# A change to a kernel

A Trainium2 kernel in Tile. Each change is traced through the code before it is run; then its result is given, and at the end why.

## The reference

~~~python
import jax, jax.numpy as jnp
from jax import lax
import numpy as np
D_MODEL = 2048
BATCH = 1
SEQ = 512
DEPTH = 1
HEAD_DIM = 128
N_Q_HEADS = 8
N_KV_HEADS = 2
Q_GROUP = N_Q_HEADS // N_KV_HEADS
ATTN_W = N_Q_HEADS * HEAD_DIM
KV_W = N_KV_HEADS * HEAD_DIM
Q_BLOCK = 128
ROPE_AXIS_DIM = HEAD_DIM // 2
ROPE_THETA = 10000.0
GRID_W = 64
CONV_W = D_MODEL // 2
CONV_K = 3
OFF_Q = 0
OFF_K = OFF_Q + ATTN_W
OFF_V = OFF_K + KV_W
OFF_CH = OFF_V + KV_W
OFF_CB = OFF_CH + CONV_W
OFF_CC = OFF_CB + CONV_W
OFF_GA = OFF_CC + CONV_W
OFF_GC = OFF_GA + D_MODEL
W_IN = OFF_GC + D_MODEL
PEER_HEADS = 8
PEER_N_KEYS = 128
PEER_N_EXPERTS = PEER_N_KEYS * PEER_N_KEYS
PEER_DK = 256
PEER_HALF = PEER_DK // 2
PEER_TOPK = 16
PEER_CHUNK = 128
PLE_DIM = 256
EPS = 1e-6
kernel_name = 'hybrid_gqa_shortconv_peer_encoder_block'
def rms_norm(x, g):
    xf = x.astype(jnp.float32)
    y = xf * lax.rsqrt(jnp.mean(xf * xf, axis=-1, keepdims=True) + EPS)
    return (y * g.astype(jnp.float32)).astype(x.dtype)
def axial_rope_tables(S):
    rows = S // GRID_W
    row = jnp.repeat(jnp.arange(rows, dtype=jnp.int32), GRID_W, total_repeat_length=S)
    col = jnp.tile(jnp.arange(GRID_W, dtype=jnp.int32), rows)
    inv = ROPE_THETA ** (-jnp.arange(0, ROPE_AXIS_DIM, 2, dtype=jnp.float32) / ROPE_AXIS_DIM)
    ang_r = row.astype(jnp.float32)[:, None] * inv[None, :]
    ang_c = col.astype(jnp.float32)[:, None] * inv[None, :]
    ang = jnp.concatenate([ang_r, ang_r, ang_c, ang_c], axis=-1)
    return jnp.cos(ang), jnp.sin(ang)
def apply_rope(x, cos, sin):
    xf = x.astype(jnp.float32)
    xs = xf.reshape(*x.shape[:-1], 2, 2, ROPE_AXIS_DIM // 2)
    rot = jnp.stack([-xs[..., 1, :], xs[..., 0, :]], axis=-2).reshape(x.shape)
    return (xf * cos[None, :, None, :] + rot * sin[None, :, None, :]).astype(x.dtype)
def block_attention(q, k, v):
    B, S = q.shape[0], q.shape[1]
    nblk = S // Q_BLOCK
    qb = q.reshape(B, nblk, Q_BLOCK, N_KV_HEADS, Q_GROUP, HEAD_DIM).transpose(1, 0, 3, 4, 2, 5)
    kt = k.transpose(0, 2, 1, 3)
    vt = v.transpose(0, 2, 1, 3)
    scale = HEAD_DIM ** -0.5
    def one_block(qblk):
        s = jnp.einsum('bkgqd,bksd->bkgqs', qblk, kt).astype(jnp.float32) * scale
        pr = jax.nn.softmax(s, axis=-1).astype(vt.dtype)
        return jnp.einsum('bkgqs,bksd->bkgqd', pr, vt)
    o = lax.map(one_block, qb)
    return o.transpose(1, 0, 4, 2, 3, 5).reshape(B, S, ATTN_W)
def short_conv(u, w):
    return lax.conv_general_dilated(
        u, w[:, None, :].astype(u.dtype), window_strides=(1,), padding=((1, 1),),
        dimension_numbers=('NWC', 'WIO', 'NWC'), feature_group_count=u.shape[-1])
def peer(h, w_q, sub_keys, u, v):
    B, S, D = h.shape
    T = B * S
    hc = h.reshape(T // PEER_CHUNK, PEER_CHUNK, D)
    def one_chunk(xc):
        q = (xc @ w_q).reshape(PEER_CHUNK, PEER_HEADS, 2, PEER_HALF)
        s = jnp.einsum('thpc,hpnc->thpn', q, sub_keys).astype(jnp.float32)
        sv, si = lax.top_k(s, PEER_TOPK)
        cand = (sv[:, :, 0, :, None] + sv[:, :, 1, None, :]).reshape(PEER_CHUNK, PEER_HEADS, PEER_TOPK * PEER_TOPK)
        cidx = (si[:, :, 0, :, None] * PEER_N_KEYS + si[:, :, 1, None, :]).reshape(PEER_CHUNK, PEER_HEADS, PEER_TOPK * PEER_TOPK)
        tv, tpos = lax.top_k(cand, PEER_TOPK)
        eidx = jnp.take_along_axis(cidx, tpos, axis=-1)
        gate = jax.nn.softmax(tv, axis=-1).astype(xc.dtype)
        a = jnp.einsum('td,thkd->thk', xc, u[eidx])
        hid = jax.nn.gelu(a, approximate=False) * gate
        return jnp.einsum('thk,thkd->td', hid, v[eidx])
    return lax.map(one_chunk, hc).reshape(B, S, D)
def setup_inputs(seed: int = 0) -> dict:
    key = jax.random.key(seed)
    ks = jax.random.split(key, 20)
    f32 = jnp.float32
    nrm = lambda k, shape, s: jax.random.normal(k, shape, f32) * s
    gain = lambda k, shape: 1.0 + 0.05 * jax.random.normal(k, shape, f32)
    return {
        'x': nrm(ks[0], (BATCH, SEQ, D_MODEL), 1.0),
        'p': nrm(ks[1], (DEPTH, BATCH, SEQ, PLE_DIM), 1.0),
        'g_mix': gain(ks[2], (DEPTH, D_MODEL)),
        'w_in': nrm(ks[3], (DEPTH, D_MODEL, W_IN), D_MODEL ** -0.5),
        'g_q': gain(ks[4], (DEPTH, HEAD_DIM)),
        'g_k': gain(ks[5], (DEPTH, HEAD_DIM)),
        'conv_w': nrm(ks[6], (DEPTH, CONV_K, CONV_W), CONV_K ** -0.5),
        'w_attn_out': nrm(ks[7], (DEPTH, ATTN_W, D_MODEL), ATTN_W ** -0.5),
        'w_conv_out': nrm(ks[8], (DEPTH, CONV_W, D_MODEL), CONV_W ** -0.5),
        'w_out': nrm(ks[9], (DEPTH, D_MODEL, D_MODEL), D_MODEL ** -0.5),
        'g_ffn': gain(ks[10], (DEPTH, D_MODEL)),
        'w_peer_q': nrm(ks[11], (DEPTH, D_MODEL, PEER_HEADS * PEER_DK), D_MODEL ** -0.5),
        'peer_sub_keys': nrm(ks[12], (DEPTH, PEER_HEADS, 2, PEER_N_KEYS, PEER_HALF), PEER_HALF ** -0.5),
        'peer_u': nrm(ks[13], (DEPTH, PEER_N_EXPERTS, D_MODEL), D_MODEL ** -0.5),
        'peer_v': nrm(ks[14], (DEPTH, PEER_N_EXPERTS, D_MODEL), PEER_HEADS ** -0.5),
        'g_ple': gain(ks[15], (DEPTH, D_MODEL)),
        'w_ple': nrm(ks[16], (DEPTH, PLE_DIM, D_MODEL), PLE_DIM ** -0.5),
        'w_ple_gate': nrm(ks[17], (DEPTH, D_MODEL, D_MODEL), D_MODEL ** -0.5),
    }
def reference(x, p, g_mix, w_in, g_q, g_k, conv_w, w_attn_out, w_conv_out, w_out,
              g_ffn, w_peer_q, peer_sub_keys, peer_u, peer_v, g_ple, w_ple, w_ple_gate):
    B, S, _ = x.shape
    cos, sin = axial_rope_tables(S)
    for i in range(DEPTH):
        h = rms_norm(x, g_mix[i])
        z = h @ w_in[i]
        q = z[..., OFF_Q:OFF_K].reshape(B, S, N_Q_HEADS, HEAD_DIM)
        k = z[..., OFF_K:OFF_V].reshape(B, S, N_KV_HEADS, HEAD_DIM)
        v = z[..., OFF_V:OFF_CH].reshape(B, S, N_KV_HEADS, HEAD_DIM)
        c_h = z[..., OFF_CH:OFF_CB]
        c_b = z[..., OFF_CB:OFF_CC]
        c_c = z[..., OFF_CC:OFF_GA]
        gate_a = z[..., OFF_GA:OFF_GC]
        gate_c = z[..., OFF_GC:W_IN]
        q = apply_rope(rms_norm(q, g_q[i]), cos, sin)
        k = apply_rope(rms_norm(k, g_k[i]), cos, sin)
        y_attn = block_attention(q, k, v) @ w_attn_out[i]
        y_conv = (c_b * short_conv(c_c * c_h, conv_w[i])) @ w_conv_out[i]
        merged = jax.nn.sigmoid(gate_a) * y_attn + jax.nn.sigmoid(gate_c) * y_conv
        x = x + merged @ w_out[i]
        x = x + peer(rms_norm(x, g_ffn[i]), w_peer_q[i], peer_sub_keys[i], peer_u[i], peer_v[i])
        x = x + (p[i] @ w_ple[i]) * jax.nn.sigmoid(rms_norm(x, g_ple[i]) @ w_ple_gate[i])
    return x
_drawn_inputs = setup_inputs
def setup_inputs(seed=0):
    import zlib
    import numpy as np
    out = dict(_drawn_inputs(seed))
    spreads = {}
    factors = {'g_q': 8.0, 'g_k': 7.56, 'g_ple': 6.606}
    for name, (base, spread) in spreads.items():
        noise = np.random.default_rng([zlib.crc32(name.encode()), seed]).standard_normal(out[name].shape)
        drawn = base * np.exp(spread * noise) if base else spread * noise
        out[name] = __import__('jax').numpy.asarray(drawn.astype(out[name].dtype))
    for name, factor in factors.items():
        out[name] = (out[name] * factor).astype(out[name].dtype)
    return out
~~~

## The kernel

This version passes the check below. Parts that the changes do not touch are left out, as marked.

~~~python
from contextlib import ExitStack
import numpy as np
import concourse.bass as bass
import concourse.tile as tile
from concourse import mybir
from concourse._compat import with_exitstack
F32 = mybir.dt.float32
F32R = mybir.dt.float32r
BF16 = mybir.dt.bfloat16
I32 = mybir.dt.int32
U32 = mybir.dt.uint32
AF = mybir.ActivationFunctionType
ALU = mybir.AluOpType
AX = mybir.AxisListType
P = 128
D = 2048
S = 512
NB = S // P
KC = D // P
HD = 128
NQ, NKV = 8, 2
ATTN_W = 1024
KV_W = 256
CONV_W = 1024
OFF_CH = ATTN_W + 2 * KV_W
OFF_CB = OFF_CH + CONV_W
OFF_CC = OFF_CB + CONV_W
OFF_GA = OFF_CC + CONV_W
OFF_GC = OFF_GA + D
W_IN = OFF_GC + D
PH = 8
TOPK = 16
PLE = 256
EPS = 1e-6
GRID_W = 64
NE = 16384
KKY = 2
WSG = 1
BGQ = 2.2
WSR = 8
BGA = 1.0
BGE = 0
LA = 24
BGV = 1.5
WSP = 8
WS0 = 4
BGF = 1.6
EV0 = 2
BG0 = 1.2
BGU = 1.33
BGP = 2.3
WSL = 0
BG1 = 2.2
BG2 = 1.5
BGD = 1.7
STEP = 2.45
VB = 7
WSH = 8
LAGC = 8
AHEAD = 3
NACT = 1
NROWS = 4
@with_exitstack
def block_kernel(ctx: ExitStack, tc: tile.TileContext, a, out):
    nc = tc.nc
    ctx.enter_context(tc.manual_schedule())
    def pool(name, bufs=1, **kw):
        return tc.tile_pool(name=name, bufs=bufs, **kw)
    cp = ctx.enter_context(pool("const"))
    wp = ctx.enter_context(pool("wts", side="right"))
    dp = ctx.enter_context(pool("dram", space=bass.MemoryType.DRAM))
    pp = ctx.enter_context(pool("psum", space=bass.MemoryType.PSUM))
    LOW, HIGH = ("b0", "b1", "b2", "b3"), ("b4", "b5", "b6", "b7")
    highs = ExitStack()
    high = [highs.enter_context(pool("psum_high", space=bass.MemoryType.PSUM))]
    every = [LOW + HIGH]
    banks_used = {}
    def bank(name, group=None):
        group = group or every[0]
# ... lines 80 to 92 stand in the diff
            while self.loaded < len(self.items):
# ... lines 94 to 100 stand in the diff
                else:
                    nc.sync.dma_start(t.rearrange("p (k n) -> p k n", k=kn), src)
                t = t.rearrange("p (k n) -> p k n", k=kn)
                kp = kn if raw else 512 // nn
                first = len(self.parts)
# ... lines 106 to 114 stand in the diff
                    h = wp.tile(sh, F32R, name="wh", tag="wh", bufs=4)
                    l = wp.tile(sh, F32R, name="wl", tag="wl", bufs=4)
                    nc.scalar.activation(h, t, AF.Copy)
                    self.turn = self.turn % 8 + self.share
                    (nc.gpsimd if self.turn >= 8 else nc.vector).tensor_sub(l, t, h.bitcast(F32))
                    self.parts[i] = ((h, l), raw)
                self.done = i + 1
        def next(self):
            self.load()
            first, kp, kn = self.halves[self.used]
            self.used += 1
            self.load()
            stream = self
            class Piece:
                def __getitem__(self, j):
                    i = first + j // kp
                    stream.split(i + AHEAD)
                    t, raw = stream.parts[i]
                    if raw:
                        return t[:, j % kp, :]
                    return t[0][:, j % kp, :], t[1][:, j % kp, :]
            return Piece()
    class Ring:
# ... lines 138 to 148 stand in the diff
    def laid(name, kn0, nn0, off=0):
        w = a[name]
        def piece(k0, kn, n0, nn):
            j, n = k0 // kn0, kn // kn0
            assert nn == nn0 and (n0 - off) % nn == 0 and n * kn0 == kn and j * kn0 == k0
            i = (n0 - off) // nn
            if n == 1:
                return w[i, j].rearrange("p (k n) -> p k n", n=nn)
            return w[i, j:j + n].rearrange("g p (k n) -> p g k n", n=nn)
        return piece
    ring = Ring()
    ws = Stream()
    wi = laid("w_in_qkv", 2, 512)
    wic = laid("w_in_conv", 8, P, OFF_CH)
    wif = laid("w_in_gates", 4, 256, OFF_GA)
    w_ao, w_co = laid("w_attn_out", 4, 256), laid("w_conv_out", 4, 256)
    w_o, w_pq = laid("w_out", 2, 512), laid("w_peer_q", 4, 256)
    w_pg, w_pl = laid("w_ple_gate", 2, 512), laid("w_ple", 2, 512)
    def cols_f(w, kt, n0, raw=False, tile_of=None):
        for k0 in range(0, kt, 4):
            ws.add(w, k0, 4, n0, 256, raw, tile_of)
    def cols_t(w, kt, n0):
        for k0 in range(0, kt, 2):
            ws.add(w, k0, 2, n0, 512)
    for first in (True, False):
        for n in range(3 if first else 2):
            cols_t(wi, KC, n * 512)
        for c in range(8):
            for off in (OFF_CH, OFF_CC, OFF_CB):
                for k0 in (0, 8):
                    ws.add(wic, k0, 8, off + P * c, P, first, ring if first else None)
        for p_ in range(8):
            r = ring if first else None
            cols_f(wif, KC, OFF_GA + 256 * p_, False, r)
            cols_f(wif, KC, OFF_GC + 256 * p_, False, r)
            cols_f(w_ao, 8, 256 * p_, False, r)
            cols_f(w_co, 8, 256 * p_, False, r)
        for n in range(4):
            cols_t(w_o, KC, n * 512)
        for h in range(PH):
            cols_f(w_pq, KC, 256 * h, first)
    def mm3(ps, ah, al, bh, bl, first, last):
        nc.tensor.matmul(ps, ah, bh, start=first, stop=False)
        nc.tensor.matmul(ps, ah, bl, start=False, stop=False)
        nc.tensor.matmul(ps, al, bh, start=False, stop=last)
    ident = cp.tile([P, P], F32, name="ident")
    nc.gpsimd.memset(ident, 0.0)
    nc.gpsimd.affine_select(out=ident, in_=ident, compare_op=ALU.not_equal, fill=1.0, base=0,
                            pattern=[[-1, P]], channel_multiplier=1)
    def bcast(src, n):
        return bass.AP(tensor=src.tensor, offset=src.offset, ap=[[0, P], [1, n]])
    def rstd_of(ss, n, scale, dst, tmp_pool, nm):
        v = tmp_pool.tile([P, n], F32, name=nm + "v", tag="nt_v")
        r = tmp_pool.tile([P, n], F32, name=nm + "r", tag="nt_r")
        q = tmp_pool.tile([P, n], F32, name=nm + "q", tag="nt_q")
        nc.vector.tensor_scalar(v, ss, scale, EPS, op0=ALU.mult, op1=ALU.add)
        nc.scalar.activation(r, v, AF.Sqrt)
        nc.vector.reciprocal(r, r)
        nc.vector.tensor_mul(q, r, r)
        nc.vector.tensor_mul(q, q, v)
        nc.vector.tensor_scalar(q, q, -0.5, 1.5, op0=ALU.mult, op1=ALU.add)
        nc.vector.tensor_mul(dst, r, q)
    sm = ctx.enter_context(pool("small"))
    def transposed(src, hT, lT, b, nm):
        get = src if callable(src) else lambda q4: src[:, q4 * 512:(q4 + 1) * 512]
        ahead = [get(0), get(1)]
        late = []
        for q4 in range(4):
            s_ = ahead.pop(0)
            ps = bank(nm, LOW + HIGH[:2])
            for j in range(4):
                nc.tensor.transpose(ps[:, j * P:(j + 1) * P], s_[:, j * P:(j + 1) * P], ident)
            if q4 + 2 < 4:
                ahead.append(get(q4 + 2))
            pv = ps.rearrange("p (j t) -> p j t", t=P)
            hs = hT[:, q4 * 4:q4 * 4 + 4, b * P:(b + 1) * P]
            nc.scalar.activation(hs, pv, AF.Copy)
            late.append((lT[:, q4 * 4:q4 * 4 + 4, b * P:(b + 1) * P], pv, hs))
# ... lines 227 to 231 left out
    def turner(srcs, gain, tile_of, group=None, keep=None):
        scaled = {}
        def scale(q4):
            if q4 < 4:
                cs_ = slice(q4 * 512, (q4 + 1) * 512)
                for i, (x, r, dst, b) in enumerate(srcs):
                    t = scaled[q4, i] = tile_of()
                    nc.vector.scalar_tensor_tensor(t, x[:, cs_], r, gain[:, cs_], op0=ALU.mult, op1=ALU.mult)
                    if keep is not None and i == 0:
                        nc.scalar.activation(keep[:, cs_], t, AF.Copy)
        def turn(q4):
# ... lines 243 to 265 left out
        turn(0)
        return turn
# ... lines 268 to 270 left out
    u_t, v_t = a["peer_u"][0], a["peer_v"][0]
    gd = dp.tile([16, P, P, 16], F32, name="gd")
    gad = dp.tile([LA - LAGC, P, TB], F32, name="gad")
    x1d = dp.tile([2, P, D], F32, name="x1d")
    x2d = dp.tile([P, D], F32, name="x2d")
    idxA, gateA, dots, rsA, gp, x2A = {}, {}, {}, {}, [], {}
    def block_tiles(p_, b):
        idxA[b] = p_.tile([P, P], I32, name=f"idx{b}")
        gateA[b] = p_.tile([P, P], F32, name=f"gateA{b}")
        dots[b] = p_.tile([P, P], F32, name=f"dots{b}")
    def rows(nm="rows"):
        return rp.tile([P, D], F32, name=nm, tag="rows", bufs=NROWS)
    tbufs = [4]
    def tmp(shape, dt=F32, nm="t1"):
        return lt.tile([P] + shape, dt, name=nm, tag="t1", bufs=tbufs[0])
# ... lines 286 to 291 left out
    class Bg:
# ... lines 293 to 296 left out
        def fill(self):
            while self.gens:
                s = getattr(self, "held", None) or next(self.gens[0], None)
                self.held = None
                if s is None:
                    self.gens.pop(0)
                elif self.out + s[0] > NROWS:
                    self.held = s
# ... lines 305 to 333 left out
    def u_steps(b, h):
        if b and h == 0:
            g = []
            def issue_h2():
                g.extend([rows("gffn1"), rows("x1")])
                nc.gpsimd.dma_start(g[0], bcast(a["g_ffn"], D))
# ... lines 340 to 386 left out
    def w_out(srcs, xts, us):
        nb = len(xts)
        ssn = sm.tile([P, nb, 4], F32, name="ssn", tag="ssn")
        for n in range(4):
            pss = [bank("wo") for _ in range(nb)]
            ns = slice(n * 512, (n + 1) * 512)
            for kt in range(8):
                w = ws.next()
                for j in range(2):
                    k = kt * 2 + j
                    for i, (h, l, t0) in enumerate(srcs):
                        mm3(pss[i], h[:, k, t0:t0 + P], l[:, k, t0:t0 + P], w[j][0], w[j][1],
# ... lines 399 to 407 left out
        rstd_of(ssr, nb, 1.0 / D, rs1, sm, "n1")
        return rs1
    def load_gffn(t):
        nc.sync.dma_start(t, bcast(a["g_ffn"], D))
# ... lines 412 to 432 left out
    class Sel:
# ... lines 434 to 438 left out
        def head(self, h, hp):
            nb, tv = self.nb, self.tv
            def t_(shape, dt, n, bufs=1):
                return lt.tile([P, nb] + shape, dt, name=n, tag=n, bufs=bufs)
# ... lines 443 to 496 left out
    def scores(h, psA, psB, sel, blk):
        qA = tmp([256], nm="qa")
        nc.scalar.activation(qA, psA[:, :256], AF.Copy)
        hp = lt.tile([P, sel.nb, 2, P], F32, name="hp", tag="hp", bufs=2)
        if psB:
            qB = lt.tile([P, 2, TB], F32, name="qb", tag="h2B", bufs=6)
# ... lines 503 to 531 left out
    def peer_q(tA, tB, sel, blk, us, before=None):
# ... lines 533 to 579 left out
    x1_0 = fp.tile([P, D], F32, name="x1_0")
# ... lines 581 to 592 left out
    def tokens_by_512(blocks, us=0, also=None, group=None):
        pss = [bank("qkv", group) for _ in blocks]
        for kt in range(8):
            w = ws.next()
            for j in range(2):
                k = kt * 2 + j
                for ps, b in zip(pss, blocks):
                    (xh, xl), t0 = h_of(b)
                    mm3(ps, xh[:, k, t0:t0 + P], xl[:, k, t0:t0 + P], w[j][0], w[j][1], k == 0, k == KC - 1)
# ... lines 602 to 605 left out
    with pool("p0", side="right") as p0:
        gmix = p0.tile([P, D], F32, name="gmix")
        xs = [x1_0] + [rows("x0") for _ in range(NB - 1)]
        for b in range(NB):
            if b:
                nc.sync.dma_start(xs[b], xv[b])
            else:
                for x in range(2):
                    cs_ = slice(x * (D // 2), (x + 1) * (D // 2))
                    nc.sync.dma_start(xs[b][:, cs_], xv[b, :, cs_])
                warm = sm.tile([P, 1], F32, name="warm", tag="rs0", bufs=4)
                nc.scalar.activation(warm, ident[:, :1], AF.Sqrt)
            if b == 0:
                nc.sync.dma_start(gmix, bcast(a["g_mix"], D))
# ... lines 620 to 628 left out
        def rms_x(b):
            sq = p0.tile([P, D], BF16, name="sq0")
            ss = sm.tile([P, 2], F32, name="ss0", bufs=2)
            rs = sm.tile([P, 1], F32, name="rs0", bufs=4)
            n = 2 if b == 0 else 1
            for x in range(n):
                cs_ = slice(x * (D // n), (x + 1) * (D // n))
# ... lines 636 to 638 left out
            rstd_of(ss[:, :1], 1, 1.0 / D, rs, sm, "n0")
            return rs
        def scale_x(b, rs, eng):
# ... lines 642 to 646 left out
            elif eng is nc.gpsimd:
# ... lines 648 to 652 left out
        def turn_x(b, hb):
            (hH, hL), t0 = h_of(b)
            transposed(hb, hH, hL, t0 // P, "tp0")
# ... lines 656 to 701 left out
    def turned(parts, dst):
        ps = bank("qkt", att_banks[0])
        n = len(parts)
        for j, t in enumerate(parts):
# ... lines 706 to 709 left out
    def att_steps(qT, nq):
        with pool("soft", side="right") as sp:
            PT, prev, avq = {}, [], []
            def finish(h, b, pr):
# ... lines 714 to 716 left out
                if b == 0:
                    PT[h] = sp.tile([P, 4, nq * P], F32, name="PT", bufs=2)
# ... lines 719 to 729 left out
            for h in range(NQ):
                for b in range(nq):
# ... lines 732 to 735 left out
                    mx = sm.tile([P, 1], F32, name="mx", bufs=2)
                    sum_ = sm.tile([P, 1], F32, name="sum", bufs=2)
                    pr = sp.tile([P, S], F32, name="pr", bufs=3)
# ... lines 739 to 765 left out
    def conv_steps(x, nt, out_, us):
        no = out_[0].shape[2]
        with pool("cv") as cv:
            for c in range(8):
                got = []
                yield from conv_bank(got, x, nt, "ch", us)
                u = cv.tile([P, nt], F32, name="chs", bufs=2)
# ... lines 773 to 775 left out
                o = cv.tile([P, no], F32, name="cvo", bufs=2)
# ... lines 777 to 791 left out
    def side_by_side(main, other, every, us):
        live = True
        for i, _ in enumerate(main):
            if live and i % every == 0:
                live = next(other, 0) is None
                bg(us)
        while live:
            live = next(other, 0) is None
# ... lines 800 to 831 left out
    ws.share = WSG
# ... lines 833 to 836 left out
    def merged_T():
        for p_, m in prev:
# ... lines 839 to 842 left out
            hs = mA[0][:, 2 * p_:2 * p_ + 2, :]
            nc.scalar.activation(hs, pv, AF.Copy)
            nc.vector.tensor_sub(mA[1][:, 2 * p_:2 * p_ + 2, :], pv, hs.bitcast(F32))
        prev.clear()
    for p_ in range(8):
# ... lines 848 to 864 left out
        prev.append((p_, r["ga"]))
# ... lines 866 to 873 left out
    gp.append(gps.enter_context(pool("psum_rows", space=bass.MemoryType.PSUM)).tile([P, D], F32, name="gp"))
    tA = [lt.tile([P, KC, P], F32, name="tA", tag="tAH")]
    turn = turner([(x1_0, rs[:, 0:1], tA, 0)], gffn, lambda: lt.tile([P, 512], F32, name="h2T", bufs=3),
                  ("b2",), gp[0])
    sel = Sel(1)
    ws.share = WS0
    bg.out = 1
    rest = peer_q(tA, None, sel, 0, BGE, lambda k4: turn(k4 + 1))
    ws.share = WSR
# ... lines 883 to 922 left out
    with pool("mix2") as m2:
        for p_ in range(8):
            sg = {}
            for nm, xh, xl, kt in (("ga", hH, hL, KC), ("gc", hH, hL, KC), ("ya", attnH, attnL, 8),
# ... lines 927 to 930 left out
                    for n in range(2):
                        ns = slice(n * P, (n + 1) * P)
                        for j in range(4):
                            k = k4 * 4 + j
                            mm3(pss[n][:, :TR], w[j][0][:, ns], w[j][1][:, ns], xh[:, k, :], xl[:, k, :],
                                k == 0, k == kt - 1)
                    bg(BG1)
                for n in range(2):
                    ps = pss[n][:, :TR]
                    if nm == "ga":
                        sg[n] = mrg[:, p_ * 2 + n, :]
                        nc.scalar.activation(sg[n], ps, AF.Sigmoid)
                    elif nm == "gc":
                        sg["gc", n] = m2.tile([P, TR], F32, name="sgc", bufs=2)
                        nc.scalar.activation(sg["gc", n], ps, AF.Sigmoid)
                    elif nm == "ya":
                        nc.vector.tensor_mul(sg[n], ps, sg[n])
                    else:
                        g = sg["gc", n]
                        nc.vector.tensor_mul(g, ps, g)
                        nc.vector.tensor_add(sg[n], sg[n], g)
    mixb.close()
    mixs.close()
    acts.close()
    ac = ctx.enter_context(pool("accb"))
    accB = [ac.tile([P, D], F32, name=f"accB{b}") for b in range(2)]
    block_tiles(ac, 1)
    ring = ac.tile([P, 9, TB], F32, name="ring")
    mns = ExitStack()
    mn = mns.enter_context(pool("main"))
    picks = mn.tile([P, 4, TB], F32, name="picks")
    pickT = [picks[:, i, :] for i in range(4)]
    def tB_pair():
        return [mn.tile([P, KC, TB], F32R, name="tB" + s, tag="tB" + s) for s in "HL"]
    lts = ExitStack()
    lta = lts.enter_context(pool("tA"))
    x1_1 = lta.tile([P, D], F32, name="x1_1")
    mA, mB = tA_pair(), tB_pair()
    for c in range(0, KC, 2):
        for dst, t0 in ((mA, 0), (mB, P)):
            t = mrg[:, c:c + 2, t0:t0 + dst[0].shape[2]]
            h = dst[0][:, c:c + 2, :]
            nc.scalar.activation(h, t, AF.Copy)
            nc.vector.tensor_sub(dst[1][:, c:c + 2, :], t, h.bitcast(F32))
    mrs.close()
    tbufs[0] = 3
    lt = lts.enter_context(pool("late", side="right"))
    nc.sync.dma_start(x1_1, xv[1])
    for b in range(2):
        nc.sync.dma_start(accB[b], xv[2 + b])
    gffn = load_gffn(ring[:, :8, :].rearrange("p c t -> p (c t)"))
    keysT = load_keys(lt.tile([P, D], F32, name="keysT", tag="k8"))
    rs = w_out([(mA[0], mA[1], 0), (mB[0], mB[1], 0), (mB[0], mB[1], P)], [x1_1] + accB, BG1)
    nc.sync.dma_start(x1d[1], x1_1)
    tA, tB = tA_pair(), tB_pair()
    rsA[1] = rs[:, 0:1]
    turn = turner([(accB[0], rs[:, 1:2], tB, 0), (accB[1], rs[:, 2:3], tB, 1), (x1_1, rs[:, 0:1], tA, 0)], gffn,
                  lambda: lt.tile([P, 512], F32, name="h2B", tag="h2B", bufs=6))
    for q in range(1, 4):
        turn(q)
    sel = Sel(3)
    ws.share = WSH
    sel_rest = peer_q(tA, tB, sel, 1, BG2)
    dns = ExitStack()
    def prepare():
        nonlocal dn
        yield from sel_rest
        finish_A(1, sel)
        yield 3.0
        for b in range(2):
            ps = bank("pkt", ("b2",))
            for i, t in enumerate((sel.ij[0], sel.ij[1], sel.gate)):
                nc.tensor.transpose(ps[:, i * P:(i + 1) * P], t[:, 1 + b, :], ident)
            for i in range(3):
                nc.scalar.activation(pickT[i][:, b * P:(b + 1) * P], ps[:, i * P:(i + 1) * P], AF.Copy)
        nc.scalar.mul(pickT[3], pickT[0], -1.0)
        lts.close()
# ... lines 1008 to 1014 stand in the diff
            for i in range(NACT):
                nc.scalar.activation(oi[:, i, :], oi[:, i, :], AF.Relu, bias=pickT[2][:, t0 + i:t0 + i + 1],
                                     scale=-4.0)
            nc.vector.tensor_tensor(oj, pickT[1][:, t0:t0 + 4, None].to_broadcast([P, 4, P]),
                                    io128[:, None, :].to_broadcast([P, 4, P]), op=ALU.is_equal)
            for i in range(NACT, 4):
                t = slice(t0 + i, t0 + i + 1)
                (nc.gpsimd if i == NACT else nc.vector).tensor_scalar(
                    oi[:, i, :], io128, pickT[0][:, t], pickT[2][:, t], op0=ALU.is_equal, op1=ALU.mult)
            return oj, oi
        nxt = [one_hots(4 * i) for i in range(3)]
        for tg in range(16):
            st = dn.tile([P, P, 16], F32, name="Gst", tag="G", bufs=2)
            for q in range(4):
                t0 = tg * 16 + q * 4
                oj, oi = nxt.pop(0)
                if t0 + 12 < TB:
                    nxt.append(one_hots(t0 + 12))
                ps = bank("Gp", ("b2", "b3"))
                for i in range(4):
                    nc.tensor.matmul(ps[:, i * P:(i + 1) * P], oj[:, i, :], oi[:, i, :], start=True, stop=True)
                nc.scalar.activation(st[:, :, q * 4:q * 4 + 4].rearrange("p i t -> p t i"),
                                     ps.rearrange("p (t i) -> p t i", t=4), AF.Copy)
                yield 1.3
            nc.scalar.dma_start(gd[tg], st)
    dn = None
    NCH = NE // P
    LAG = LAGC
# ... lines 1043 to 1071 stand in the diff
        (nc.gpsimd if q == 3 or (c < LA and q == 1) else nc.vector).tensor_sub(l, t, h.bitcast(F32))
        uq[c, q] = (h, l)
    def A(c, q, ps):
        h, l = uq.pop((c, q))
        for j in range(4):
            k = q * 4 + j
            mm3(ps, h[:, j, :], l[:, j, :], tB[0][:, k, :], tB[1][:, k, :], k == 0, k == KC - 1)
    def hid_of(c):
        i = c % 2
        if i == 0:
            hidp[c // 2] = [dn.tile([P, 2, TB], F32R, name="hid" + s, tag="hid" + s, bufs=4) for s in "HL"]
        h, l = hidp[c // 2]
        g = gt[c // 8][:, :, c % 8, :]
        if c < SP:
            t = picks[:, c % 4, :]
        else:
            t = ga.pop(c)
        nc.vector.tensor_mul(t.rearrange("p (g t) -> p g t", t=16), t.rearrange("p (g t) -> p g t", t=16), g)
        nc.scalar.activation(h[:, i, :], t, AF.Copy)
        nc.vector.tensor_sub(l[:, i, :], t, h[:, i, :].bitcast(F32))
        if 0 < c < SP - 3:
            load_ga(c + 3)
    def load_ga(c):
        nc.sync.dma_start(picks[:, c % 4, :], gad[c])
    def V(r, q, tb):
        ps = bank("o", ("b2", "b3"))
        ts_ = slice(tb * P, (tb + 1) * P)
# ... lines 1099 to 1109 stand in the diff
    sums = []
    def add_up():
        while sums:
            square(*sums.pop(0))
        while full:
            q, tb, v, last = full.pop()
            o = accB[tb][:, q * 512:(q + 1) * 512]
# ... lines 1117 to 1133 stand in the diff
        nonlocal gple, x2_0, praw, pT
        th = mn.tile([P, 2, D], F32, name="last", tag="tBH")
        tl = mn.tile([P, 2, 2, S], F32R, name="pT", tag="tBL")
        gple, x2_0 = th[:, 0], th[:, 1]
        pT = [tl[:, 0], tl[:, 1]]
        praw = picks.rearrange("p (j c) t -> p j (c t)", j=2)
        nc.sync.dma_start(praw, a["p_cols"].rearrange("p (j t) -> p j t", t=S))
        nc.sync.dma_start(gple, bcast(a["g_ple"], D))
        nc.sync.dma_start(x2_0, x2d)
        spare.extend(picks[:, 2 * i:2 * i + 2].rearrange("p c t -> p (c t)") for i in range(2))
        spare.extend(ring[:, 2 * i:2 * i + 2].rearrange("p c t -> p (c t)") for i in range(4))
        ws.restart(WSP)
        for first in (True, False):
            for n in range(4):
                cols_t(w_pl, 2, n * 512)
            for n in range(4):
                cols_t(w_pg, KC, n * 512)
    gple = x2_0 = praw = pT = None
    spare = []
    prep = prepare()
    only = [False]
    SP = LA - LAG
    def v_step(n):
        d = n // 2
        if n % 2 == 0:
            g = (d + 10) // 8
            if d % 8 == 6 and 1 < g < NCH // 8:
                load_G(g)
# ... lines 1162 to 1180 stand in the diff
            for _ in prep:
                pass
            for i in range(4):
                load_ga(i)
        if c == LA - 4:
# ... lines 1186 to 1198 stand in the diff
            for n in range(2 * SP):
                v_step(n)
                bg(BGV)
        only[0] = c >= NCH or c == LA - 1
        if c == NCH:
            last_tables()
        if c == NCH + 2:
            ws.load()
            for j in range(2):
                nc.scalar.activation(pT[0][:, j], praw[:, j], AF.Copy)
                nc.gpsimd.tensor_sub(pT[1][:, j], praw[:, j], pT[0][:, j].bitcast(F32))
        if c == NCH + LAG - 1:
            ws.split(3)
        for q in range(4):
            if c < NCH:
                A(c, q, pa)
            if c + 1 < NCH:
                split_u(c + 1, q)
            if c < LA:
                dve += BGD
                while dve > 0:
                    dve -= next(prep, 100.0)
            if q % 2 == 1 and c >= LA:
                v_step(2 * (c - LAG) + q // 2)
            bg((BG0 if c < LA - 5 else BG0 / 3) if c < LA else BGU if c < NCH else BGV / 2)
        if c < NCH:
            t = ring[:, c % 9, :]
            nc.scalar.activation(t, pa, AF.Gelu)
            if c < SP:
                nc.scalar.dma_start(gad[c], t)
            else:
                ga[c] = t
    add_up()
    add_up()
    dns.close()
    ov = out[0].rearrange("(b p) d -> b p d", p=P)
    lps = ExitStack()
    lp = lps.enter_context(pool("ple"))
    x2 = [x2_0, None] + accB
    spare.extend(lp.tile([P, 512], F32, name="kept", bufs=6) for _ in range(6))
    def embed(blocks, ssq, us):
        nb = len(blocks)
        zH, zL = (lp.tile([P, KC, nb * P], F32R, name=nm, tag=nm) for nm in ("zH", "zL"))
        ss = sm.tile([P, nb], F32, name="ss3", tag="ss3")
        rs = sm.tile([P, nb], F32, name="rs3", tag="rs3")
        nc.vector.reduce_sum(ss, ssq, axis=AX.X)
        rstd_of(ss, nb, 1.0 / D, rs, sm, "n3")
        pws, turn = [], None
        for n in range(4):
            w = ws.next()
            ps = [bank("pw", LOW if nb > 1 else HIGH) for _ in blocks]
            for j in range(2):
                for i, b in enumerate(blocks):
                    bs = slice(b * P, (b + 1) * P)
                    mm3(ps[i], pT[0][:, j, bs], pT[1][:, j, bs], w[j][0], w[j][1], j == 0, j == 1)
            if nb > 1:
                pws.append([spare.pop() for _ in blocks])
                for i in range(nb):
                    nc.scalar.activation(pws[n][i], ps[i], AF.Copy)
            else:
                pws.append(ps)
            if n == 1:
                turn = turner([(x2[b], rs[:, i:i + 1], (zH, zL), i) for i, b in enumerate(blocks)], gple,
                              lambda: lp.tile([P, 512], F32, name="h3", tag="h3", bufs=6), LOW)
            if n > 1:
                turn(n - 1)
        turn(3)
        for n in range(4):
            ns = slice(n * 512, (n + 1) * 512)
            gts = [bank("gt", LOW) for _ in blocks]
            for k0 in range(0, KC, 2):
                w = ws.next()
                for j in range(2):
                    k = k0 + j
                    for i in range(nb):
                        bs = slice(i * P, (i + 1) * P)
                        mm3(gts[i], zH[:, k, bs], zL[:, k, bs], *w[j], k == 0, k == KC - 1)
                if n or k0 > 2:
                    bg(us)
            for i, b in enumerate(blocks):
                sg = lp.tile([P, 512], F32, name="sg3", bufs=2)
                nc.scalar.activation(sg, gts[i], AF.Sigmoid)
                nc.vector.tensor_mul(sg, pws[n][i], sg)
                nc.vector.tensor_add(x2[b][:, ns], x2[b][:, ns], sg)
                nc.sync.dma_start(ov[b][:, ns], x2[b][:, ns])
    embed([2, 3, 0], ssq[:, :3], BGP)
    bg.drain()
    gps.close()
    high[0] = ctx.enter_context(pool("psum_last", space=bass.MemoryType.PSUM))
    x2[1] = x2A[1]
    ws.share = WSL
    embed([1], ssq[:, 3:], 0)
    lps.close()
    mns.close()
_INS = ["x", "p", "g_mix", "w_in", "g_q", "g_k", "conv_w", "w_attn_out", "w_conv_out", "w_out",
        "g_ffn", "w_peer_q", "peer_sub_keys", "peer_u", "peer_v", "g_ple", "w_ple", "w_ple_gate"]
_FLAT = {"g_mix", "g_q", "g_k", "g_ffn", "g_ple"}
_PIECES = {"w_attn_out": (4, 256), "w_conv_out": (4, 256), "w_out": (2, 512), "w_peer_q": (4, 256),
           "w_ple": (2, 512), "w_ple_gate": (2, 512)}
def rope_tables():
    half = HD // 2
    pos = np.arange(S)
    inv = (np.float32(10000.0) ** (-np.arange(0, half, 2, dtype=np.float32) / np.float32(half))).astype(np.float32)
    row = (pos // GRID_W).astype(np.float32)[:, None] * inv[None, :]
    col = (pos % GRID_W).astype(np.float32)[:, None] * inv[None, :]
    ang = np.concatenate([row, row, col, col], axis=-1).astype(np.float32)
    sign = np.where((np.arange(HD) // 32) % 2 == 0, -1.0, 1.0).astype(np.float32)
    return np.cos(ang).astype(np.float32), (np.sin(ang) * sign).astype(np.float32)
def columns_first(u):
    u = np.asarray(u).reshape(NE // P, P, KC, P)
    return np.ascontiguousarray(u.transpose(0, 3, 2, 1)).reshape(NE // P, P, D)
def pieces(w, kn, nn):
    w = np.asarray(w)
    k, n = w.shape
    w = w.reshape(k // (kn * P), kn, P, n // nn, nn)
    return np.ascontiguousarray(w.transpose(3, 0, 2, 1, 4)).reshape(n // nn, k // (kn * P), P, kn * nn)
def kernel(**inputs):
    import concourse.bacc as _bacc
    from concourse.bass_utils import run_bass_kernel_spmd as _run
    nc = _bacc.Bacc("TRN2", target_bir_lowering=False, num_devices=1)
    arrays, aps = {}, {}
    def give(name, v):
        v = np.ascontiguousarray(v)
        arrays[f"in_{name}_dram"] = v
        aps[name] = nc.dram_tensor(f"in_{name}_dram", v.shape, mybir.dt.from_np(v.dtype),
                                   kind="ExternalInput").ap()
        if name in _FLAT:
            aps[name] = aps[name][0]
    for name in _INS:
        if name in _PIECES:
            give(name, pieces(inputs[name][0], *_PIECES[name]))
        elif name == "w_in":
            give("w_in_qkv", pieces(inputs[name][0][:, :OFF_CH], 2, 512))
            give("w_in_conv", pieces(inputs[name][0][:, OFF_CH:OFF_GA], 8, P))
            give("w_in_gates", pieces(inputs[name][0][:, OFF_GA:], 4, 256))
        elif name == "p":
            give("p_cols", pieces(np.asarray(inputs[name])[0, 0].T, 2, S)[0, 0])
        elif name == "peer_sub_keys":
            keys = np.asarray(inputs[name])[0].reshape(2 * PH, P, P)
# ... lines 1338 to 1344 stand in the diff
    give("rope_sin", sin)
    out = nc.dram_tensor("out_dram", (1, S, D), F32, kind="ExternalOutput").ap()
    with tile.TileContext(nc) as tc:
        block_kernel(tc, aps, out)
    r = _run(nc, [arrays], core_ids=[0])
    return r.results[0]["out_dram"]
~~~

## The check

Each version is built for the chip and then run in the instruction-level simulator with its race detector on. The run must end, and the outputs must be finite and agree with the reference within bounds. A version can fail by a data race, a semaphore race, a deadlock, NaN or inf, wrong values, a read of memory that it has not written, or a refusal by the build. The simulator fills memory that was never written with NaN and refuses most reads of bytes that still belong to an earlier tile. Tile gives a tile its slot at its first write; tiles of one tag take their slots in the order in which the code first writes them, while other ready work may be reordered; a deadlock over slots is found when the kernel is built.

## Change 1, to the kernel above

~~~diff
--- before.py
+++ after.py
@@ -80,13 +80,25 @@
         i = banks_used[group] = banks_used.get(group, -1) + 1
         tag = group[i % len(group)]
         return (pp if tag in LOW else high[0]).tile([P, 512], F32, name=name, tag=tag, bufs=1)
+    raw = wp.tile([P, 4, 1024], F32, name="wraw")
+    raw_next, raw_held = [0], [None] * 4
+    def raw_slot():
+        raw_next[0] = (raw_next[0] + 1) % 4
+        return raw[:, raw_next[0]]
+    def raw_free(stream):
+        held = raw_held[(raw_next[0] + 1) % 4]
+        if held is None:
+            return True
+        last, is_raw, i = held
+        return i + 1 < stream.used if is_raw else last < stream.done
     class Stream:
         def __init__(self):
             self.items, self.loaded, self.parts, self.halves = [], 0, [], []
-            self.used, self.share, self.turn = 0, 0, 0
+            self.used, self.share, self.turn, self.done = 0, 0, 0, 0
         def restart(self, share):
             self.__init__()
-            self.done, self.share = 0, share
+            self.share = share
+            raw_held[:] = [None] * 4
         def add(self, w, k0, kn, n0, nn, raw=False, tile_of=None):
             self.items.append((w, k0, kn, n0, nn, raw, tile_of))
         def load(self, n=4):
@@ -94,7 +106,10 @@
                 w, k0, kn, n0, nn, raw, tile_of = self.items[self.loaded]
                 if self.loaded >= self.used + getattr(tile_of, "depth", n):
                     break
-                t = tile_of() if tile_of else wp.tile([P, kn * nn], F32, name="wraw", tag="wraw", bufs=4)
+                in_slot = not tile_of or tile_of.in_slot()
+                if in_slot and not raw_free(self):
+                    break
+                t = tile_of() if tile_of else raw_slot()
                 src = w(k0, kn, n0, nn)
                 if len(src.shape) == 4:
                     nc.sync.dma_start(t.rearrange("p (g k n) -> p g k n", g=src.shape[1], n=nn), src)
@@ -106,9 +121,11 @@
                 for k in range(0, kn, kp):
                     self.parts.append((t[:, k:k + kp, :], raw))
                 self.halves.append((first, kp, kn))
+                if in_slot:
+                    raw_held[raw_next[0]] = (len(self.parts) - 1, raw, self.loaded)
                 self.loaded += 1
         def split(self, upto):
-            for i in range(getattr(self, "done", 0), min(upto + 1, len(self.parts))):
+            for i in range(self.done, min(upto + 1, len(self.parts))):
                 t, raw = self.parts[i]
                 if not raw:
                     sh = [P, t.shape[1], t.shape[2]]
@@ -138,11 +155,13 @@
         depth = 4 + 2 * NROWS - 1
         def __init__(self):
             self.i = 0
+        def in_slot(self):
+            return self.i % (4 + 2 * NROWS) < 4
         def __call__(self):
             i = self.i % (4 + 2 * NROWS)
             self.i += 1
             if i < 4:
-                return wp.tile([P, 1024], F32, name="wraw", tag="wraw", bufs=4)
+                return raw_slot()
             if i % 2 == 0:
                 self.t = rows("wring")
             return self.t[:, i % 2 * 1024:(i % 2 + 1) * 1024]
@@ -1008,7 +1027,7 @@
         dn = dns.enter_context(pool("dense"))
         yield 1.0
         def one_hots(t0):
-            oj = dn.tile([P, 4, P], F32, name="oj", tag="vraw", bufs=4)
+            oj = dn.tile([P, 4, P], F32, name="oj", tag="vl" if t0 % 8 else "vh", bufs=VB)
             oi = dn.tile([P, 4, P], F32, name="oi", tag="vh" if t0 % 8 else "vl", bufs=VB)
             for i in range(NACT):
                 nc.scalar.activation(oi[:, i, :], io128, AF.Abs, bias=pickT[3][:, t0 + i:t0 + i + 1])
@@ -1043,29 +1062,28 @@
     uq, ga, hidp, gt = {}, {}, {}, {}
     uraw, vraw, vspl = {}, {}, {}
     def load_u(c):
-        for s in range(2):
-            t = wp.tile([P, D // 2], F32, name="uraw", tag="wraw", bufs=4)
-            nc.sync.dma_start(t, a["peer_u_cols"][c, :, s * 1024:(s + 1) * 1024])
-            uraw[c, s] = t.rearrange("p (k e) -> p k e", e=P)
-    def load_v(p_, q):
-        t = dn.tile([P, 2, 512], F32, name="vraw", tag="vraw", bufs=4)
-        nc.sync.dma_start(t, a["peer_v_tiles"][p_, q].rearrange("p (c d) -> p c d", c=2))
-        vraw[p_, q] = t
-    def split_v(p_, q, parts):
-        t = vraw[p_, q]
+        t = raw[:, c % 2 * 2:c % 2 * 2 + 2].rearrange("p s n -> p (s n)")
+        nc.sync.dma_start(t, a["peer_u_cols"][c])
+        uraw[c] = t.rearrange("p (k e) -> p k e", e=P)
+    def load_v(r, q):
+        t = dn.tile([P, 4, 512], F32, name="vraw", tag="vraw", bufs=2)
+        nc.sync.dma_start(t.rearrange("p c d -> p (c d)"), a["peer_v_tiles"][r, q])
+        vraw[r, q] = t
+    def split_v(r, q, parts):
+        t = vraw[r, q]
         for i in parts:
             h = dn.tile([P, 512], F32R, name="vh", tag="vh", bufs=VB)
             l = dn.tile([P, 512], F32R, name="vl", tag="vl", bufs=VB)
             nc.scalar.activation(h, t[:, i, :], AF.Copy)
-            (nc.vector if only[0] and i else nc.gpsimd).tensor_sub(l, t[:, i, :], h.bitcast(F32))
-            vspl[p_, q, i] = (h, l)
+            (nc.vector if only[0] and i % 2 else nc.gpsimd).tensor_sub(l, t[:, i, :], h.bitcast(F32))
+            vspl[r, q, i] = (h, l)
     def load_G(g8):
         t = dn.tile([P, 16, 8, 16], F32, name="G", tag="G", bufs=2)
         nc.sync.dma_start(t.rearrange("p g i t -> p g (i t)"),
                           gd[:, :, g8 * 8:(g8 + 1) * 8, :].rearrange("g j i t -> j g (i t)"))
         gt[g8] = t
     def split_u(c, q):
-        t = uraw[c, q // 2][:, q % 2 * 4:q % 2 * 4 + 4, :]
+        t = uraw[c][:, q * 4:q * 4 + 4, :]
         h = wp.tile([P, 4, P], F32R, name="uh", tag="wh", bufs=4)
         l = wp.tile([P, 4, P], F32R, name="ul", tag="wl", bufs=4)
         nc.scalar.activation(h, t, AF.Copy)
@@ -1099,11 +1117,11 @@
         for c in range(4):
             h, l = hidp[2 * r + c // 2]
             i = c % 2
-            vh, vl = vspl[2 * r + c // 2, q, i]
+            vh, vl = vspl[r, q, c]
             mm3(ps, h[:, i, ts_], l[:, i, ts_], vh, vl, c == 0, c == 3)
         if tb:
             for c in range(4):
-                del vspl[2 * r + c // 2, q, c % 2]
+                del vspl[r, q, c]
         add_up()
         full.append((q, tb, ps, r == NCH // 4 - 1))
     full = []
@@ -1117,17 +1135,17 @@
             nc.vector.tensor_add(o, v, o)
             if last:
                 sums.append((o, ssq[:, tb, q:q + 1]))
-    vq = [(2 * r + s, q) for r in range(NCH // 4) for q in range(4) for s in range(2)]
+    vq = [(r, q) for r in range(NCH // 4) for q in range(4)]
     vi = [0, 0]
     def v_load(n):
         for _ in range(n):
             if vi[0] < len(vq):
                 load_v(*vq[vi[0]])
                 vi[0] += 1
-    def v_split(parts=(0, 1)):
+    def v_split(parts):
         if vi[1] < len(vq):
             split_v(*vq[vi[1]], parts)
-            if 1 in parts:
+            if 3 in parts:
                 del vraw[vq[vi[1]]]
                 vi[1] += 1
     def last_tables():
@@ -1162,19 +1180,21 @@
             for i in {0: (), 1: (d + 3,), 2: (d + 3,), 3: (d + 3, d + 4)}[d % 4]:
                 if i < NCH:
                     hid_of(i)
-        v_load(1)
-        v_split((0, 1) if n % 2 == 0 else (0,))
+        if n % 2 == 0:
+            v_load(1)
+        v_split((0, 1) if n % 2 == 0 else (2,))
         V(n // 8, n // 2 % 4, n % 2)
         if n % 2:
-            v_split((1,))
+            v_split((3,))
     load_u(0)
+    load_u(1)
     for q in range(4):
         split_u(0, q)
         next(prep, None)
     pa, dve = None, 0.0
     for c in range(NCH + LAG):
-        if c + 1 < NCH:
-            load_u(c + 1)
+        if c + 2 < NCH:
+            load_u(c + 2)
         if c < NCH:
             pa = bank("a", ("b0", "b1"))[:, :TB]
         if c == LA - 5:
@@ -1186,13 +1206,11 @@
             load_G(0)
         if c == LA - 3:
             load_G(1)
-        if LA - 4 < c < LA:
+        if c in (LA - 3, LA - 2):
             v_load(1)
         if c == LA - 1:
             only[0] = True
-            v_split()
-            v_load(1)
-            v_split()
+            v_split((0, 1, 2, 3))
         if c == LA:
             for i in range(4):
                 hid_of(i)
@@ -1338,7 +1356,7 @@
             give("peer_keys_cols", keys.transpose(2, 0, 1).reshape(P, 2 * PH * P))
         else:
             give(name, np.ascontiguousarray(inputs[name]))
-    give("peer_v_tiles", pieces(inputs["peer_v"][0], 2, 512).transpose(1, 0, 2, 3))
+    give("peer_v_tiles", pieces(inputs["peer_v"][0], 4, 512).transpose(1, 0, 2, 3))
     give("peer_u_cols", columns_first(inputs["peer_u"][0]))
     cos, sin = rope_tables()
     give("rope_cos", cos)
~~~

### Trace

1. Hunks in order.
 - `raw` is one [P, 4, 1024] F32 tile in `wp`, with `raw_next`, `raw_held`, `raw_slot` and `raw_free`. `done` moves into `__init__`, and `restart` clears `raw_held`.
 - `load` tests `in_slot` and `raw_free`, takes `raw_slot()`, then records the holder.
 - `split` reads `self.done`; `Ring` gains `in_slot` and returns `raw_slot()`.
 - `oj` leaves tag `vraw` for `vl`/`vh`.
 - `load_u` writes one whole column block into half of `raw`. `load_v` takes four chunks per tile with 2 bufs. `split_v`, `V`, `vq` and `v_split` are re-keyed to (r, q, c).
 - `v_step`, the loop prologue and the `v_load` points move; the host packs `peer_v_tiles` by 4.

2. Slot shapes. The pieces are 2x512, 8x128 and 4x256, each 1024 elements, so `raw[:, i]` of [P, 1024] fits every `t.rearrange`. Inside `load` and `split` the name `raw` is a local flag, while `raw_slot` uses the enclosing tile, so the shadowing is harmless. Space: `wraw` was 4 x 4096 B and is now 16384 B in one tile. `vraw` was 4 x 4096 B and is now 2 x 8192 B. `oj` is 2048 B, as are `vh` and `vl`. No growth.

3. Can a load be traced before the last read of its slot's old bytes? With one tile for all slots, a DMA issued earlier in program order than a read would change the value, so `raw_free` has to hold.
 - For a split item it asks `last < stream.done`. `split` sets `done = i + 1` only after the Copy and the subtraction of part i are issued. The DMA comes later in the code, and Tile orders it behind both reads.
 - For a raw item it asks `i + 1 < stream.used`, so item i+1 must have been handed out. In `next`, the first `load` runs with item i still unfreed, and the second runs after `used` grew to i+1, where i+1 < i+1 is false. Item i is freed only in the call that hands out i+1. A consumer taking one piece at a time has issued its matmuls by then; the convolution's consumer lies in left-out lines.

4. Index agreement: `raw_free` looks at `(raw_next[0] + 1) % 4`, `raw_slot` advances to exactly that, and the record is stored at `raw_next[0]`. The first load gives slot 1, then 2, 3, 0, and the fifth load meets slot 1 again. `Ring.in_slot` reads `self.i` before the call increments it, so both use the same residue of 12.

5. Can the new `break` leave `self.halves[self.used]` missing? Item `used` needs the slot of an item at least four earlier. If that item is split, reading item used-1 has called `split(i + AHEAD)`, so `done` is past it. If it is raw, i+1 <= used-3 < used. So item `used` always loads in the first `load`. With the ring of depth 11, raw item i+12 becomes loadable at used = i+2, exactly when `raw_free` turns true. For the raw `w_pq` pieces (depth 4) the load comes one call later, which is still in time.

6. `u` blocks. `load_u(c)` writes slots 2(c%2) and 2(c%2)+1.
 - Prologue: `load_u(0)` fills 0 and 1, `load_u(1)` fills 2 and 3, then `split_u(0, 0..3)` runs.
 - Trip 0: `load_u(2)` overwrites 0 and 1 after all four `split_u(0, q)`; trip 0 then splits block 1.
 - Trip 60: `load_u(62)` overwrites block 60, split during trip 59.
 - Trip 125 loads block 127, and trip 126 splits it.
 Tile makes each DMA wait for the reads already traced. Could unsplit query weights still sit in `raw` at `load_u(0)`? `peer_q` is left out. In the old code `load_u(0)` took slots of the same tag and `split_u(0, ...)` stood on ScalarE before later `prep` work, so a backlog of unsplit pieces that left fewer than two slots free would likely have stuck there. No printed line shows an overwrite.

7. `u` layout: `columns_first` gives [P, KC*P] with k major, and `t` is viewed as "p (k e)". Index `q * 4 : q * 4 + 4` selects k = 4q..4q+3, which `A` consumes. The two halves of `raw` are contiguous, so merging "s n" is a plain view.

8. `v` layout: `pieces(v, 4, 512)` gives [4, 32, 128, 2048]; the transpose gives [32, 4, 128, 2048]. `[r, q]` is [128, 2048], matching `p (c d)`. Row block 4r+c multiplies `hidp[2r + c//2]` entry c%2, which is chunk 4r+c. Correct pairing.

9. `v` schedule. Trips 21 and 22 (LA-3, LA-2) load entries 0 and 1. Trip 23 splits entry 0 in four pairs and `3 in parts` advances `vi[1]`.
 - Step 0 loads entry 2 into the slot entry 0 left and splits parts 0, 1 of entry 1: 6 pairs live. `V` reads 4.
 - Step 1 splits part 2: 7 live, equal to VB. `V` with tb 1 is the last reader of entry 0; then part 3 takes a slot freed by already issued matmuls.
 - Step 2 loads entry 3 where entry 1 was, again after its last read.
 A deadlock would need an eighth pair before `V`, and none is asked for.
 - Last: trip 135, q=3 gives n = 2*127+1 = 255, so r=31, q=3, tb=1, entry 127. Step 254 finds `vi[0]` and `vi[1]` at 128, and both helpers do nothing. `del vspl[r, q, c]` removes four distinct keys.

10. One-hots. t0 is a multiple of 4; t0%8==0 uses `vh` for `oj` and `vl` for `oi`, and 4 swaps them. Each group takes one of each tag; three groups plus a new one means 4 live out of 7. `for _ in prep: pass` makes sure that they are drained by trip 19, before the first `split_v`. Operands stay F32 in SBUF, with the old shapes.

11. Tail: `restart` clears `raw_held` at c = 128, and `ws.load()` follows at trip 130. The last `u` split was traced at trip 126, so the four weight DMAs overwrite used bytes. `ws.split(3)` does parts 0..3; the first `next` finds item 0's last part 1 < done 4 and reloads.

12. Engines: `split_v` subtracts SBUF operands on GpSimd or VectorE, neither from PSUM; `V` keeps banks b2 and b3, so no bank changes hands.

13. Weighing: the riskiest new access is the DMA into a slot of the shared `raw` tile, closed by `return i + 1 < stream.used if is_raw else last < stream.done`, and for `u` by issuing `load_u(c + 2)` after the splits of c. The tightest count is 7 pairs against VB = 7, which fits. What remains is the unseen raw consumer in the convolution and the unseen `peer_q`. The forecast is a pass.

Verdict before the run: it passes the check (chance of passing: 86 in 100).

### Result

The version passed the check. It also gave the right result on a Trainium2 chip.

## Why change 1 passed

A near version gave wrong values:

~~~text
output 0 (1, 512, 2048): relative error 5.803e-01 (under 2e-2 is asked for); farthest at (0, 173, 1697): -0.25464296340942383 for 5.023045063018799
~~~

From that version to this one:

~~~diff
--- before.py
+++ after.py
@@ -82,15 +82,22 @@
         return (pp if tag in LOW else high[0]).tile([P, 512], F32, name=name, tag=tag, bufs=1)
     raw = wp.tile([P, 4, 1024], F32, name="wraw")
-    raw_used = [0]
+    raw_next, raw_held = [0], [None] * 4
     def raw_slot():
-        raw_used[0] += 1
-        return raw[:, raw_used[0] % 4]
+        raw_next[0] = (raw_next[0] + 1) % 4
+        return raw[:, raw_next[0]]
+    def raw_free(stream):
+        held = raw_held[(raw_next[0] + 1) % 4]
+        if held is None:
+            return True
+        last, is_raw, i = held
+        return i + 1 < stream.used if is_raw else last < stream.done
     class Stream:
         def __init__(self):
             self.items, self.loaded, self.parts, self.halves = [], 0, [], []
-            self.used, self.share, self.turn = 0, 0, 0
+            self.used, self.share, self.turn, self.done = 0, 0, 0, 0
         def restart(self, share):
             self.__init__()
-            self.done, self.share = 0, share
+            self.share = share
+            raw_held[:] = [None] * 4
         def add(self, w, k0, kn, n0, nn, raw=False, tile_of=None):
             self.items.append((w, k0, kn, n0, nn, raw, tile_of))
@@ -99,4 +106,7 @@
                 w, k0, kn, n0, nn, raw, tile_of = self.items[self.loaded]
                 if self.loaded >= self.used + getattr(tile_of, "depth", n):
+                    break
+                in_slot = not tile_of or tile_of.in_slot()
+                if in_slot and not raw_free(self):
                     break
                 t = tile_of() if tile_of else raw_slot()
@@ -112,7 +122,9 @@
                     self.parts.append((t[:, k:k + kp, :], raw))
                 self.halves.append((first, kp, kn))
+                if in_slot:
+                    raw_held[raw_next[0]] = (len(self.parts) - 1, raw, self.loaded)
                 self.loaded += 1
         def split(self, upto):
-            for i in range(getattr(self, "done", 0), min(upto + 1, len(self.parts))):
+            for i in range(self.done, min(upto + 1, len(self.parts))):
                 t, raw = self.parts[i]
                 if not raw:
@@ -144,4 +156,6 @@
         def __init__(self):
             self.i = 0
+        def in_slot(self):
+            return self.i % (4 + 2 * NROWS) < 4
         def __call__(self):
             i = self.i % (4 + 2 * NROWS)
@@ -1174,4 +1188,5 @@
             v_split((3,))
     load_u(0)
+    load_u(1)
     for q in range(4):
         split_u(0, q)
@@ -1179,6 +1194,6 @@
     pa, dve = None, 0.0
     for c in range(NCH + LAG):
-        if c + 1 < NCH:
-            load_u(c + 1)
+        if c + 2 < NCH:
+            load_u(c + 2)
         if c < NCH:
             pa = bank("a", ("b0", "b1"))[:, :TB]
~~~

The easiest break was a weight DMA issued in the code ahead of the last read of its slot. With `raw` as one long-lived tile, `raw_slot()` creates no new tile whose slot must first be released. Tile only keeps the accesses in the order the code writes them, so an early DMA replaces unread bytes without any race.

The near version's `load` had only the depth test, `self.loaded >= self.used + getattr(tile_of, "depth", n)`. In the first `next`, `used` becomes 1 and item 4 goes into item 0's slot, whose parts `ws.split(2)` has already split. At the 24 query/key/value pieces it breaks: with `used` 20, item 23 loads, then ring items 24 to 27 (depth 11) take the slots of 20 to 23. Raw `w_pq` item i + 4 is also loaded inside the call that hands out i. Finite but foreign weights fit the relative error 5.803e-01; which overwrite contributed most was not run.

Here `if in_slot and not raw_free(self): break` holds the DMA until `last < stream.done`, or for raw pieces `i + 1 < stream.used`. The rule comes from the code: every read must be issued before the overwrite. The `load_u` shift is not the cure, since `load_u(c + 1)` already overwrote a block whose splits were issued.

The trace in hindsight. Step 3 decided it: it asked whether a DMA can be issued before the last read of its slot and closed that with both arms of `raw_free`. Step 5 showed that the new `break` starves no piece; its counts (i + 12 loadable at `used` = i + 2, `w_pq` one call later) recount correctly.



Step 3 left the convolution's consumer to left-out lines, and step 6 reasoned about `peer_q` partly from the old code's likely behaviour. The pass shows no harmful overwrite at either place in the simulator, and the chip's right result agrees. The trace did not work the handover from piece 23 to ring piece 24, the strongest case for the guard.

To carry over. When rotating pool tiles become slices of one long-lived tile, check at each load, the first call and any change of prefetch depth included, that every read of the slot's old piece is already issued in the code.
